# A change to a kernel

A Trainium2 kernel in Tile. Each change is traced through the code before it is run; then its result is given, and at the end why.

## The inputs

From the reference program:

~~~python
D_MODEL = 1024
BATCH = 1
SEQ = 512
DEPTH = 1
HEAD_DIM = 64
MOBA_HEADS = 8
MOBA_BLOCK = 256
MOBA_TOPK = 3
DSA_HEADS = 8
DSA_MAX_TOPK = 256
IDX_HEADS = 8
IDX_DIM = 64
N_GROUPS = 4
EXPERTS_PER_GROUP = 8
N_EXPERTS = N_GROUPS * EXPERTS_PER_GROUP
EXPERT_TOPK = 2
EXPERT_FF = 512
DISPATCH_BLOCK = 256
Q_CHUNK = 128
ROPE_THETA = 10000.0
RMS_EPS = 1e-6
NEG = -1e30
MOBA_WIDTH = MOBA_HEADS * HEAD_DIM
DSA_WIDTH = DSA_HEADS * HEAD_DIM
IDX_SCALE = (IDX_HEADS * IDX_DIM) ** -0.5
IN_SIZES = (MOBA_WIDTH,) * 3 + (DSA_WIDTH,) * 3 + (IDX_HEADS * IDX_DIM, IDX_DIM, IDX_HEADS, D_MODEL, D_MODEL)
IN_COLS = sum(IN_SIZES)
SPLIT_POINTS = tuple(int(v) for v in np.cumsum(IN_SIZES)[:-1])
kernel_name = "hybrid_moba_dsa_hier_moe_block"
_drawn_inputs = setup_inputs
def setup_inputs(seed: int = 0) -> dict:
    key = jax.random.key(seed)
    ks = jax.random.split(key, 16)
    nrm = jax.random.normal
    f32 = jnp.float32
    return {
        "x": nrm(ks[0], (BATCH, SEQ, D_MODEL), f32),
        "g_mix": 1.0 + 0.02 * nrm(ks[1], (DEPTH, D_MODEL), f32),
        "w_in": nrm(ks[2], (DEPTH, D_MODEL, IN_COLS), f32) * D_MODEL ** -0.5,
        "w_proj_a": nrm(ks[3], (DEPTH, MOBA_WIDTH, D_MODEL), f32) * MOBA_WIDTH ** -0.5,
        "w_proj_b": nrm(ks[4], (DEPTH, DSA_WIDTH, D_MODEL), f32) * DSA_WIDTH ** -0.5,
        "w_out": nrm(ks[5], (DEPTH, D_MODEL, D_MODEL), f32) * D_MODEL ** -0.5,
        "g_ffn": 1.0 + 0.02 * nrm(ks[6], (DEPTH, D_MODEL), f32),
        "w_group": nrm(ks[7], (DEPTH, D_MODEL, N_GROUPS), f32) * D_MODEL ** -0.5,
        "b_group": 0.01 * nrm(ks[8], (DEPTH, N_GROUPS), f32),
        "w_expert": nrm(ks[9], (DEPTH, D_MODEL, N_EXPERTS), f32) * D_MODEL ** -0.5,
        "b_expert": 0.01 * nrm(ks[10], (DEPTH, N_EXPERTS), f32),
        "w1": nrm(ks[11], (DEPTH, N_EXPERTS, D_MODEL, EXPERT_FF), f32) * D_MODEL ** -0.5,
        "w3": nrm(ks[12], (DEPTH, N_EXPERTS, D_MODEL, EXPERT_FF), f32) * D_MODEL ** -0.5,
        "w2": nrm(ks[13], (DEPTH, N_EXPERTS, EXPERT_FF, D_MODEL), f32) * EXPERT_FF ** -0.5,
        "g_final": 1.0 + 0.02 * nrm(ks[14], (D_MODEL,), f32),
    }
def setup_inputs(seed=0):
    import zlib
    import numpy as np
    out = dict(_drawn_inputs(seed))
    spreads = {}
    factors = {'g_mix': 2.706, 'b_group': 15.181, 'b_expert': 14.289, 'g_final': 8.255, 'g_ffn': 4.466}
    for name, (base, spread) in spreads.items():
        noise = np.random.default_rng([zlib.crc32(name.encode()), seed]).standard_normal(out[name].shape)
        drawn = base * np.exp(spread * noise) if base else spread * noise
        out[name] = __import__('jax').numpy.asarray(drawn.astype(out[name].dtype))
    for name, factor in factors.items():
        out[name] = (out[name] * factor).astype(out[name].dtype)
    return out
~~~

## The kernel

This version passes the check below. Parts that the changes do not touch are left out, as marked.

~~~python
import math
from contextlib import ExitStack
import numpy as np
import concourse.bass as bass
import concourse.tile as tile
from concourse import mybir
from concourse._compat import with_exitstack
F32 = mybir.dt.float32
F32R = mybir.dt.float32r
BF16 = mybir.dt.bfloat16
F16 = mybir.dt.float16
I32 = mybir.dt.int32
# ... lines 13 to 15 left out
AX = mybir.AxisListType
PSUM = bass.MemoryType.PSUM
P = 128
T = 512
D = 1024
NT = T // P
NK = D // P
DH = 64
NH = 8
TOPK = 128
NE = 32
NG = 4
# ... lines 28 to 34 stand in the diff
DROP = -3e38
# ... lines 36 to 42 stand in the diff
    def put(name, a):
        first = sum(p.shape[1] for p in parts)
        C_COLS[name] = (first, a.shape[1])
        parts.append(a.astype(np.float32))
    p = np.arange(P)[:, None]
    c = np.arange(P)[None, :]
    put("ident", (p == c) * 1.0)
    put("ones", np.ones((P, P)))
    put("slot", np.broadcast_to(np.arange(CAP)[None, :] - BIGPOS, (P, CAP)))
    put("iota", np.broadcast_to(np.arange(NE)[None, :], (P, NE)))
    put("tri", (p < c) * 1.0)
    return np.concatenate(parts, 1)
def _rope_block():
    inv = np.power(np.float32(10000.0), -np.arange(0, DH, 2, dtype=np.float32) / np.float32(DH))
    ang = np.arange(T, dtype=np.float32)[None, :] * inv.astype(np.float32)[:, None]
    cs = np.tile(np.repeat(np.cos(ang), 2, 0), (2, 1))
    sn = np.tile(np.stack([-np.sin(ang), np.sin(ang)], 1).reshape(DH, T), (2, 1))
    mask = np.zeros((P, T), np.float32)
    mask[:, T - P:] = np.where(np.arange(P)[None, :] <= np.arange(P)[:, None], 0.0, NEG)
    return np.stack([cs, sn, mask], 1).astype(np.float32)
CONST = _const_block()
ROPE = _rope_block()
# ... lines 65 to 67 left out
        "ga": 3656, "gb": 4680}
PAIRS = np.arange(DH).reshape(2, DH // 2).T.reshape(-1)
def _chunk_cols(name):
    base, n = BASE[name[:2]], int(name[2:])
    if name[0] in "qk":
        return (base + DH * (4 * n + np.arange(4))[:, None] + PAIRS[None, :]).reshape(-1)
    return base + CW * n + np.arange(CW)
PRIO = 500
# ... lines 76 to 82 stand in the diff
    def add(self, pool, n, prefix):
        self.idle += [(pool, f"{prefix}{i}") for i in range(n)]
    def get(self, shape, dtype, name):
        assert self.idle, name
        assert math.prod(shape[1:]) * mybir.dt.size(dtype) <= 8192, (name, shape)
        place = self.idle.pop(0)
        self.count += 1
        t = place[0].tile(shape, dtype, tag=place[1], name=f"{name}_{self.count}")
        self.held[id(t)] = (place, t)
        return t
    def free(self, *tiles):
# ... lines 94 to 101 stand in the diff
    sm = ctx.enter_context(tc.tile_pool(name="sm", bufs=2))
    big = ctx.enter_context(tc.tile_pool(name="big", bufs=1))
    pm = ctx.enter_context(tc.tile_pool(name="pm", bufs=3, space=PSUM))
    pa = ctx.enter_context(tc.tile_pool(name="pa", bufs=2, space=PSUM))
    pt_ = ctx.enter_context(tc.tile_pool(name="pt_", bufs=2, space=PSUM))
    pb = ctx.enter_context(tc.tile_pool(name="pb", bufs=1, space=PSUM))
    S = Slots()
    S.add(big, N_SLOTS, "s")
    first_half = ExitStack()
    wp, t2r = [first_half.enter_context(tc.tile_pool(name=n, bufs=1, side="right")) for n in ("wp", "t2r")]
    upto_heads = ExitStack()
    c1, t2p = [upto_heads.enter_context(tc.tile_pool(name=n, bufs=1)) for n in ("c1", "t2p")]
    temps = {"r": (t2r, 8), "e": (t2p, 4), "p": (t2p, 3)}
    def t2(shape, dtype=F32, name="t2", tag="r"):
        return temps[tag][0].tile(shape, dtype, tag=tag, name=name, bufs=temps[tag][1])
    def small(shape, name, dtype=F32):
        return sm.tile(shape, dtype, tag=name, name=name)
    def bank(name="mm"):
        return pm.tile([P, 512], F32, tag="mm", name=name)
    def split(hi, lo, raw, eng):
        act.copy(hi, raw)
        eng.tensor_tensor(lo, raw, hi.bitcast(F32), ALU.subtract)
    def halves_of(hi, lo, src, place=None):
        n = hi.shape[2]
        for a in range(0, NK, 4):
            raw = wp.tile([P, 4, n], F32, tag="raw", name="raw", bufs=N_RAW) if place is None else place[:, a:a + 4]
            sp.dma_start(out=raw, in_=src[:, a:a + 4])
            split(hi[:, a:a + 4], lo[:, a:a + 4], raw, pool if a else dve)
            yield
    def w_pair(n=CW):
        return [wp.tile([P, NK, n], F32R, tag=name, name=name, bufs=2) for name in ("wh", "wl")]
    def load_split(src, pair=None, place=None):
        hi, lo = pair or w_pair()
        for _ in halves_of(hi, lo, src, place):
            pass
        return hi, lo
    def load_w_out(n, place=None):
        return load_split(w_out[n], [S.get([P, NK, CW], F32R, h) for h in ("woh", "wol")], place)
    xg = cp.tile([P, NK], F32, name="xg")
    sp.dma_start(out=xg, in_=g_mix)
    raws = [S.get([P, NK, n], F32, "raw") for n in (P, CW)]
    wki = w_pair(P)
    load_ki = halves_of(*wki, w_ki, raws[0])
    xraw = [S.get([P, 4, T], F32, "xraw") for _ in range(2)]
    xh = [S.get([P, 4, T], F32R, "xh") for _ in range(2)]
    xl = [S.get([P, 4, T], F32R, "xl") for _ in range(2)]
# ... lines 148 to 153 left out
        sp.dma_start(out=r, in_=xT[:, k])
        act.activation(h, r, AF.Copy, scale=xg[:, k:k + 1])
# ... lines 156 to 160 left out
    cb = cp.tile([P, C_COLS["tri"][0]], F32, name="cb")
    sp.dma_start(out=cb, in_=const[:, :cb.shape[1]])
# ... lines 163 to 165 left out
    ident, ones = cst("ident"), cst("ones")
# ... lines 167 to 174 left out
    junk = S.get([P, 2, D], F32, "junk")
    for t in range(NT):
        xt = xtok[t // 2][:, t % 2]
        sp.dma_start(out=xt, in_=x[t * P:(t + 1) * P])
        act.activation(junk[:, t % 2], xt, AF.Square, accum_out=ssq[:, t:t + 1])
    sp.dma_start(out=rc, in_=rope)
# ... lines 181 to 186 left out
    def proj_T(w, col, ps, ks=range(NK)):
        hi, lo = w
# ... lines 189 to 209 left out
    def rope_of(ps, rows=P):
# ... lines 211 to 220 left out
        w, ps = chunk(name), []
# ... lines 222 to 233 left out
    def k_stack(name, ps):
        br, n = name[1], int(name[2])
# ... lines 236 to 238 left out
        ks = K[name[1:]] = S.get([P, 4, T], F32R, name)
# ... lines 240 to 249 left out
    def v_proj(name):
        v = V[name[1]] = S.get([P, NT, 512], F32, name)
        for n in range(2):
            hi, lo = chunk(f"{name}{n}")
            for t in range(NT):
                ps = bank()[:, :CW]
                sl = slice(t * P, (t + 1) * P)
# ... lines 257 to 263 left out
    Q, K, V = {}, {}, {}
# ... lines 265 to 270 left out
    ps_k = [pa.tile([P, 512], F32, tag="sc", name="ps_k") for _ in range(2)]
    run(proj_T(w_k0, 0, ps_k[0]))
    rps = pt_.tile([P, 512], F32, tag="tr", name="rps")
# ... lines 274 to 294 left out
    def idx_scores():
# ... lines 296 to 300 left out
        for heads, i in [(range(h, h + 4), i) for h in (0, 4) for i in range(1, NT)]:
            n = (i + 1) * P
            sc = bias_b[i]
# ... lines 304 to 315 left out
    def topk(i):
        sc = bias_b[i]
        for _ in range(TOPK // 8):
# ... lines 319 to 327 left out
    def attend(quad, work):
        br, n4 = quad[0], int(quad[1])
        qs, ks, klo, v = Q[quad], K[quad], K[br], V[br]
        bias_of = causal if br == "a" else sparse
        oh, ol = oT[br]
# ... lines 333 to 341 left out
                ps = pa.tile([P, 512], F32, tag="sc", name="ps")
# ... lines 343 to 352 left out
        def transposes(pr, i):
            n = (i + 1) * P
            pts[pr, i] = []
            for e in es.pop((pr, i)):
                tr = pt_.tile([P, 512], F32, tag="tr", name="tr")
# ... lines 358 to 362 left out
        def values(pr, i):
            if i == 0:
                ops[pr] = pb.tile([P, 512], F32, tag="o", name="ops")
# ... lines 366 to 387 left out
    def gate(w, b):
        ps = bank()
# ... lines 390 to 392 left out
        act.activation(g, g, AF.Tanh, scale=0.5)
# ... lines 394 to 401 left out
    def branch_out(wo, br, b):
        oh, ol = oT[br]
        py = bank()
# ... lines 405 to 431 left out
    def together(g1, g2, share):
        owed = 0.0
        for c in g1:
            yield c
            owed += share
            while owed >= 1:
                owed -= 1
                c = next(g2, None)
                if c is not None:
                    yield c
        yield from g2
    def pair_of_outputs():
        return S.get([P, 4, T], F32R, "oh"), S.get([P, 4, T], F32R, "ol")
    def others():
        yield from qk("qi0")
        yield from together(qk("qi1", "qa1", "ka1"), idx_scores(), RATIO)
        yield "a1"
        yield from v_proj("vb")
        yield from qk("qb0", "kb0")
        yield "b0"
        yield from merge_a()
        S.free(*oT["a"])
        yield from qk("qb1", "kb1")
        yield "b1"
        yield from gates_b()
        yield "end"
# ... lines 458 to 463 left out
    S.free(K["a"], V["a"])
# ... lines 465 to 469 left out
    x2 = []
    def x2t(t):
        return x2[t // 2][:, t % 2]
    for t in range(NT):
        if t % 2 == 0:
            x2.append(S.get([P, 2, D], F32, "x2"))
        sp.dma_start(out=x2t(t), in_=x[t * P:(t + 1) * P])
    run_to(work, "b1")
    attend("b1", work)
    run_to(work, "end")
# ... lines 480 to 524 stand in the diff
            ws.append(load_w_out(2))
            raw3 = wp.tile([P, NK, CW], F32, tag="wh", name="raw3", bufs=2)
            sp.dma_start(out=raw3, in_=w_out[3])
            fetch(len(S.idle))
        for b in range(2):
            c = 2 * n + b
            g, py = gb[c], None
            gen = branch_out(wo, "b", b)
# ... lines 533 to 537 left out
            dve.scalar_tensor_tensor(g, g, 1.0, py, ALU.add, ALU.mult)
            m = ma[c // 4][:, c % 4]
            dve.tensor_tensor(m, m, g, ALU.add)
            for t in range(NT):
                mv, h, l = m[:, t * P:(t + 1) * P], mt[t][:, 0, c], mt[t][:, 1, c]
                act.activation(h, mv, AF.Copy, scale=0.5)
                dve.scalar_tensor_tensor(l, mv, 0.5, h.bitcast(F32), ALU.mult, ALU.subtract)
    S.free(*oT["b"], *ma)
    ws.append([S.get([P, NK, CW], F32R, h) for h in ("woh", "wol")])
    for a in range(0, NK, 4):
        hi, lo = [w[:, a:a + 4] for w in ws[3]]
        split(hi, lo, raw3[:, a:a + 4], pool if a else dve)
# ... lines 550 to 561 stand in the diff
    for k in range(NK):
        dve.tensor_scalar(wr[:, k], wr[:, k], gfk[:, k:k + 1], 1.0 / H2, ALU.mult, ALU.mult)
    def x2_chunk(n, t, between={}):
        hi, lo = ws[n]
        ps = bank()[:, :CW]
        for k in range(NK):
            for f, *args in between.get(k, ()):
                f(*args)
            a = mt[t][:, 0, k]
            pe.matmul(ps, a, hi[:, k], start=k == 0, stop=False)
            pe.matmul(ps, a, lo[:, k], start=False, stop=False)
            pe.matmul(ps, mt[t][:, 1, k], hi[:, k], start=False, stop=k == NK - 1)
        o = x2t(t)[:, n * CW:(n + 1) * CW]
        dve.tensor_tensor(o, ps, o, ALU.add)
# ... lines 576 to 584 stand in the diff
    ssp, pre = cp.tile([P, NT, 4], F32, name="ssp"), cp.tile([P, NT], F32, name="pre")
    zero = t2([P, NT * NL], name="zero", tag="gsel")
    dve.memset(zero, 0.0)
    pe.matmul(lps[:, :NT * NL], ident, zero, start=True, stop=False, skip_group_check=True)
    seq = [(n, t) for n in range(2) for t in range(NT)] + [(n, t) for t in range(NT) for n in (2, 3)]
    xts = {}
    def turn(n, t):
        xc = x2t(t)[:, n * CW:(n + 1) * CW]
        tr = pa.tile([P, 512], F32, tag="sc", name="xtr")
        for k in range(2):
            pe.transpose(tr[:, k * P:(k + 1) * P], xc[:, k * P:(k + 1) * P], ident)
        a = P + 2 * P * (seq.index((n, t)) % 2)
        xs = xts[n, t] = misc[:, a:a + 2 * P].rearrange("p (k q) -> p k q", k=2)
        act.copy(xs, tr[:, :CW].rearrange("p (k q) -> p k q", k=2))
        junk = t2([P, CW], name="junk", tag="gsel")
        act.activation(junk, xc, AF.Square, accum_out=ssp[:, t, n:n + 1])
        if n == 2:
            dve.tensor_reduce(pre[:, t:t + 1], ssp[:, t, 0:3], AX.X, ALU.add)
            dve.tensor_scalar(pre[:, t:t + 1], pre[:, t:t + 1], 1.0 / (D * H2 * H2), EPS / (H2 * H2), ALU.mult, ALU.add)
        if n == 3:
            r = rs2[:, t:t + 1]
            dve.scalar_tensor_tensor(r, ssp[:, t, 3:4], 1.0 / (D * H2 * H2), pre[:, t:t + 1], ALU.mult, ALU.add)
            pool.tensor_tensor(r, r, half[:, 0:1], ALU.pow)
    def logits(n, t):
        xs = xts.pop((n, t))
        for k in range(2):
            pe.matmul(lps[:, t * NL:(t + 1) * NL], xs[:, k], wr[:, 2 * n + k], start=False, stop=n + k == 4,
                      skip_group_check=True)
    routes = {}
    def route(t):
        lg = small([P, NL], "lg")
        dve.scalar_tensor_tensor(lg, lps[:, t * NL:(t + 1) * NL], rs2[:, t:t + 1], br, ALU.mult, ALU.add)
        gv, gi = small([P, 8], "gv"), small([P, 8], "gi", U32)
        dve.max(gv, lg[:, :8])
        dve.max_index(gi, gv, lg[:, :8])
        pen = small([P, NG], "pen")
        dve.tensor_scalar(pen, iota[:, :NG], gi[:, 0:1], NEG, ALU.not_equal, ALU.mult)
        el = lg[:, 8:]
        eg = el.rearrange("p (g e) -> p g e", g=NG)
        dve.tensor_tensor(eg, eg, pen.unsqueeze(2).to_broadcast([P, NG, EPG]), ALU.add)
        ev_, ei = small([P, 8], "ev"), small([P, 8], "ei", U32)
        dve.max(ev_, el)
# ... lines 627 to 643 stand in the diff
        dve.tensor_scalar(d4, lg[:, :NG], gv[:, 0:1], None, ALU.subtract)
        act.activation(d4, d4, AF.Exp, accum_out=gs)
        e2 = small([P, 1], "e2")
        dve.tensor_tensor(e2, ev_[:, 1:2], ev_[:, 0:1], ALU.subtract)
        act.activation(e2, e2, AF.Exp)
        g1, g2 = small([P, 1], "g1"), small([P, 1], "g2")
        dve.scalar_tensor_tensor(g1, e2, 1.0, gs, ALU.add, ALU.mult)
        dve.reciprocal(g1, g1)
        dve.tensor_tensor(g2, g1, e2, ALU.mult)
        ef = small([P, 1], "ef")
        dve.tensor_copy(ef, ei[:, 1:2])
# ... lines 655 to 691 stand in the diff
            fetch(len(S.idle))
        if (n, t) == seq[-1]:
            in_order.enter_context(tc.manual_schedule(engines={mybir.EngineType.PE, mybir.EngineType.DVE}))
            x2_chunk(n, t, {3: [(turn, n - 1, t)], 6: [(logits, n - 1, t)]})
        else:
            x2_chunk(n, t)
        if n < 2 and t == NT - 1:
            S.free(*ws[n])
            fetch(2 - n)
        if n == 3:
            S.free(mt[t])
            if t % 2 == 0:
                fetch(1)
        if (n, t) not in seq[-2:]:
            turn(n, t)
            logits(n, t)
            if n == 3:
                route(t)
                place(t)
                gates(t)
                h2_parts(t)
        if n == 2 and t == NT - 1:
# ... lines 714 to 951 stand in the diff
    def pk(a, nk):
        return np.ascontiguousarray(a.reshape(nk, P, -1).transpose(1, 0, 2))
# ... lines 954 to 959 stand in the diff
        "w_ch": np.stack([pk(w_in[:, _chunk_cols(n)], NK) for n in CHUNKS]),
# ... lines 961 to 973 stand in the diff
    import concourse.tile as _tile
    from concourse import mybir as _mybir
    from concourse.bass_utils import run_bass_kernel_spmd as _run
    nc = _bacc.Bacc("TRN2", target_bir_lowering=False, num_devices=1)
    laid = host_layout(inputs)
    arrays, args = {}, []
    for name in ORDER:
        a = laid[name]
        arrays[f"in_{name}_dram"] = a
        args.append(nc.dram_tensor(f"in_{name}_dram", a.shape, _mybir.dt.from_np(a.dtype), kind="ExternalInput").ap())
    args.append(nc.dram_tensor("out_0_dram", (T, D), F32, kind="ExternalOutput").ap())
    with _tile.TileContext(nc, schedule_with_timeline_sim=True) as tc:
        layer_kernel(tc, *args)
    r = _run(nc, [arrays], core_ids=[0])
    return r.results[0]["out_0_dram"].reshape(1, T, D)
~~~

## The check

Each version is built for the chip and then run in the instruction-level simulator with its race detector on. The run must end, and the outputs must be finite and agree with the reference within bounds. A version can fail by a data race, a semaphore race, a deadlock, NaN or inf, wrong values, a read of memory that it has not written, or a refusal by the build. The simulator fills memory that was never written with NaN and refuses most reads of bytes that still belong to an earlier tile. Tile gives a tile its slot at its first write; tiles of one tag take their slots in the order in which the code first writes them, while other ready work may be reordered; a deadlock over slots is found when the kernel is built.

## Change 1, to the kernel above

~~~diff
--- before.py
+++ after.py
@@ -28,7 +28,10 @@
 EPG = 8
 NL = 40
 FF = 512
-CAP = 64
+CAP = 32
+QE = 4
+NQ = NE // QE
+PIECES = 24
 CW = 256
 EPS = 1e-6
 NEG = -1e30
@@ -36,7 +39,6 @@
 BIGPOS = 1048576.0
 IDX_SCALE = (8 * 64) ** -0.5
 H2 = 1024.0
-LAST_COLS = ((0, 512), (512, 768), (768, 1024))
 C_COLS = {}
 def _const_block():
     parts = []
@@ -76,7 +78,7 @@
 SHARE = {"a0": (9.1, 4.4), "a1": (10.2, 3.4), "b0": (15.8, 6.3), "b1": (5, 3.7)}
 RATIO = 0.55
 N_RAW = 3
-N_SLOTS, N_LEFT, N_RIGHT = 14, 3, 7
+N_SLOTS, N_LEFT, N_RIGHT = 14, 3, 4
 class Slots:
     def __init__(self):
         self.idle, self.held, self.count = [], {}, 0
@@ -94,8 +96,8 @@
         for t in tiles:
             self.idle.append(self.held.pop(id(t))[0])
 @with_exitstack
-def layer_kernel(ctx: ExitStack, tc: tile.TileContext, xT, x, w_ki, w_ch, w_ab, w_out, g_mix, g_ffn8, g_ffnk, g_fin, w_r, b_r,
-                 w1, w3, w2, const, rope, out):
+def layer_kernel(ctx: ExitStack, tc: tile.TileContext, xT, x, w_ki, w_ch, w_ab, w_out, g_mix, g_ffnk, g_fin, w_r, b_r,
+                 w_e, const, rope, out):
     nc = tc.nc
     pe, act, dve, pool, sp = nc.tensor, nc.scalar, nc.vector, nc.gpsimd, nc.sync
     cp = ctx.enter_context(tc.tile_pool(name="cp", bufs=1))
@@ -480,45 +482,31 @@
     S.free(K["b"], V["b"], *xh, *xl)
     upto_heads.close()
     S.add(ctx.enter_context(tc.tile_pool(name="more0", bufs=1, reuse_waits="tile")), N_LEFT, "m0")
-    def halves():
-        for e in range(0, NE, 2):
-            for m in range(3):
-                for part in range(len(LAST_COLS) if m == 2 and e == NE - 2 else 2):
-                    for s in range(2):
-                        yield e + s, m, part
-    todo = list(halves())
-    gfn = []
-    have = {}
-    def load_half(dst, src, part, by_columns=False):
-        if by_columns:
-            c0, c1 = LAST_COLS[part]
-            src = src.rearrange("(p k) f -> p k f", p=P)[:, :, c0:c1]
-            sp.dma_start(out=dst[:, :4 * (c1 - c0)].rearrange("p (k f) -> p k f", k=4), in_=src)
-        else:
-            src = src.rearrange("(p k) f -> p (k f)", p=P)
-            sp.dma_start(out=dst, in_=src[:, part * 2048:(part + 1) * 2048])
+    todo = [(q, i) for q in range(NQ) for i in range(PIECES)]
+    gfn, have, kept = [], {}, [2]
     def fetch(n):
         for _ in range(n):
-            if not todo or len(S.idle) < 2 and len(todo) == 6 or not S.idle:
+            if not todo or len(S.idle) <= kept[0] * (todo[0][0] == NQ - 1):
                 return
-            e, m, part = todo.pop(0)
-            if (e, m, part) == (NE - 2, 2, 0):
+            if todo[0] == (NQ - 1, PIECES - 4) and not gfn:
                 gfn.append(S.get([P, D], F32, "gfn"))
                 sp.dma_start(out=gfn[0], in_=g_fin)
-            t = S.get([P, 2048], F32, "we")
-            load_half(t, (w1, w3, w2)[m][e], part, m == 2 and e >= NE - 2)
-            have[e, m, part] = t
-    def spend(e, m, part):
-        S.free(have.pop((e, m, part)))
+                if not S.idle:
+                    return
+            q, i = todo.pop(0)
+            have[q, i] = S.get([P, QE * FF], F32, "we")
+            sp.dma_start(out=have[q, i], in_=w_e[q, i])
+    def spend(q, i):
+        S.free(have.pop((q, i)))
         fetch(1)
     mt = [S.get([P, 2, NK, P], F32R, "mt") for _ in range(NT)]
     ws = [load_w_out(n) for n in range(2)]
     br = cp.tile([P, NL], F32, name="br")
     gfk = cp.tile([P, NK], F32, name="gfk")
     gf8 = cp.tile([P, NK], F32, name="gf8")
-    for dst, src in ((br, b_r), (gfk, g_ffnk), (gf8, g_ffn8)):
+    for dst, src in ((br, b_r), (gfk, g_ffnk)):
         sp.dma_start(out=dst, in_=src)
-    dve.tensor_scalar(gf8, gf8, 1.0 / H2, None, ALU.mult)
+    dve.tensor_scalar(gf8, gfk, 1.0 / H2, None, ALU.mult)
     for n in range(4):
         wo = wbs[n] if n < 2 else branch_w(1, n)
         if n == 3:
@@ -550,12 +538,12 @@
     in_order.close()
     first_half.close()
     tb = ctx.enter_context(tc.tile_pool(name="tb", bufs=1, side="right", reuse_waits="tile"))
-    temps.update({n: (tb, b) for n, b in (("sel", 1), ("gsel", 1), ("selT", 1), ("silu", 1), ("xs", 1))})
+    temps.update({n: (tb, b) for n, b in (("sel", 1), ("gsel", 1), ("selT", 1), ("silu", 2), ("hT", 2), ("xs", 1), ("y", 3))})
     S.add(ctx.enter_context(tc.tile_pool(name="more1", bufs=1, side="right", reuse_waits="tile")), N_RIGHT, "m1")
     ordered = ExitStack()
     ordered.enter_context(tc.manual_schedule(engines={mybir.EngineType.SP}))
     wr = t2([P, NK, NL], name="wr", tag="silu")
-    misc = t2([P, 5 * P], name="misc", tag="xs")
+    misc = t2([P, 5 * P], name="misc", tag="y")
     tri = misc[:, 0:P]
     sp.dma_start(out=tri, in_=const[:, C_COLS["tri"][0]:])
     sp.dma_start(out=wr, in_=w_r)
@@ -576,9 +564,8 @@
     E = {}
     G = cp.tile([P, NT, NE], F32, name="G")
     pos = cp.tile([P, NT, NE], F32, name="pos")
-    ecum = cp.tile([P, NE], F32, name="ecum")
+    ecum = cp.tile([P, 2, NE], F32, name="ecum")
     rs2 = cp.tile([P, NT], F32, name="rs2")
-    dve.memset(ecum, 0.0)
     iota = cst("iota")
     h2 = []
     lps = pb.tile([P, 512], F32, tag="o", name="lps")
@@ -627,17 +614,18 @@
         dve.max_index(ei, ev_, el)
         o1 = small([P, NE], "o1")
         dve.tensor_scalar(o1, iota, ei[:, 0:1], None, ALU.is_equal)
-        E[t] = small([P, NE], "E")
+        E[t] = sm.tile([P, NE], F32, tag=f"E{t % 2}", name="E")
         dve.scalar_tensor_tensor(E[t], iota, ei[:, 1:2], o1, ALU.is_equal, ALU.add)
         routes[t] = lg, gv, ev_, ei, o1
     def place(t):
         pps = pt_.tile([P, 512], F32, tag="tr", name="pps")
-        pe.matmul(pps[:, :NE], tri, E[t], start=True, stop=t == 0)
-        if t > 0:
-            pe.matmul(pps[:, :NE], ones, ecum, start=False, stop=True)
+        pe.matmul(pps[:, :NE], tri, E[t], start=True, stop=t % 2 == 0)
+        if t % 2:
+            pe.matmul(pps[:, :NE], ones, E[t - 1], start=False, stop=True)
         dve.scalar_tensor_tensor(pos[:, t], E[t], -BIGPOS, pps[:, :NE], ALU.mult, ALU.add)
         one_hot(sel[:, t:t + 1], 0, t, 1)
-        dve.tensor_tensor(ecum, ecum, E[t], ALU.add)
+        if t % 2:
+            dve.tensor_tensor(ecum[:, t // 2], E[t - 1], E[t], ALU.add)
     def gates(t):
         lg, gv, ev_, ei, o1 = routes.pop(t)
         d4, gs = small([P, NG], "d4"), small([P, 1], "gs")
@@ -655,37 +643,37 @@
         dve.tensor_scalar(G[:, t], iota, ef, g2, ALU.is_equal, ALU.mult)
         dve.scalar_tensor_tensor(G[:, t], o1, g1, G[:, t], ALU.mult, ALU.add)
     def h2_parts(t):
-        hv = x2t(t).rearrange("p (q k) -> p q k", k=NK)
-        ho, lo = [h2[t // 2][:, t % 2, part].rearrange("p k q -> p q k") for part in range(2)]
-        for a in (0, 64):
-            q, r = slice(a, a + 64), rs2[:, t:t + 1]
+        hv = x2t(t).rearrange("p (k q) -> p k q", k=NK)
+        ho, lo = [h2[t // 2][:, t % 2, part] for part in range(2)]
+        for a in (0, 4):
+            q, r = slice(a, a + 4), rs2[:, t:t + 1]
             act.activation(ho[:, q], hv[:, q], AF.Copy, scale=r)
             if a and t >= NT - 2:
                 dve.scalar_tensor_tensor(lo[:, q], hv[:, q], r, ho[:, q], ALU.mult, ALU.subtract)
             else:
-                f = t2([P, 64, NK], name="f", tag="selT")
+                f = t2([P, 4, P], name="f", tag="selT")
                 act.activation(f, hv[:, q], AF.Copy, scale=r)
                 pool.tensor_tensor(lo[:, q], f, ho[:, q], ALU.subtract)
     fetch(len(S.idle))
     slot = cst("slot")
-    def one_hot(dst, e, t0, nt):
-        dve.tensor_tensor(dst, slot.unsqueeze(1).unsqueeze(1).to_broadcast([P, nt, 2, CAP]),
-                          pos[:, t0:t0 + nt, e:e + 2].unsqueeze(3).to_broadcast([P, nt, 2, CAP]), ALU.is_equal)
-    def gather_block(ps, sel, width, t, ks):
+    def one_hot(dst, e, t0, nt, pos=pos):
+        dve.tensor_tensor(dst, slot.unsqueeze(1).unsqueeze(1).to_broadcast([P, nt, QE, CAP]),
+                          pos[:, t0:t0 + nt, e:e + QE].unsqueeze(3).to_broadcast([P, nt, QE, CAP]), ALU.is_equal)
+    def gather_block(ps, sel, t, ks):
+        sv = sel[:, t].rearrange("p e s -> p (e s)")
         for b, k in enumerate(ks):
-            o = ps[:, b * width:(b + 1) * width]
-            pe.matmul(o, h2[t // 2][:, t % 2, 0, k], sel, start=t + b == 0, stop=False, skip_group_check=True)
-            pe.matmul(o, h2[t // 2][:, t % 2, 1, k], sel, start=False, stop=t == NT - 1, skip_group_check=True)
-    def gather(xs, sel):
-        w = xs.shape[2]
-        per = 512 // w
-        for a in range(0, NK, per):
-            ps = bank("gps")
-            for t in range(NT):
-                gather_block(ps, sel[:, t], w, t, range(a, a + per))
-            dve.tensor_tensor(xs[:, a:a + per], ps.rearrange("p (k s) -> p k s", k=per),
-                              gf8[:, a:a + per].unsqueeze(2).to_broadcast([P, per, w]), ALU.mult)
-    sel = t2([P, NT, 2, CAP], F16, name="sel", tag="sel")
+            o = ps[:, b * P:(b + 1) * P]
+            pe.matmul(o, h2[t // 2][:, t % 2, 0, k], sv, start=t % 2 + b == 0, stop=False, skip_group_check=True)
+            pe.matmul(o, h2[t // 2][:, t % 2, 1, k], sv, start=False, stop=t % 2 == 1, skip_group_check=True)
+    def scale_out(xs, ps, h, a):
+        dve.tensor_tensor(xs[:, a:a + 4, h], ps.rearrange("p (k s) -> p k s", k=4),
+                          gf8[:, a:a + 4].unsqueeze(2).to_broadcast([P, 4, P]), ALU.mult)
+    def gather(xs, sel, h, a):
+        ps = bank("gps")
+        for t in (2 * h, 2 * h + 1):
+            gather_block(ps, sel, t, range(a, a + 4))
+        scale_out(xs, ps, h, a)
+    sel = t2([P, NT, QE, CAP], F16, name="sel", tag="sel")
     for n, t in seq:
         if n == 2 and t % 2 == 0:
             h2.append(S.get([P, 2, 2, NK, P], F16, "h2"))
@@ -714,238 +702,210 @@
             S.free(*ws[2])
             fetch(2)
     S.free(*ws[3])
-    pair0 = [bank("gps") for _ in range(2)]
-    def gather_pair0(t):
+    xs = t2([P, NK, 2, P], name="xs", tag="xs")
+    def up(m, k, hs, ps, xs, w):
+        for h in hs:
+            for e in range(QE):
+                pe.matmul(ps[h][CAP * e:CAP * (e + 1)], xs[:, k, h, CAP * e:CAP * (e + 1)], w[:, e * FF:(e + 1) * FF],
+                          start=k == 0, stop=k == NK - 1)
+    def down(k, ys, hT, w):
+        for h in range(2):
+            for e in range(QE):
+                pe.matmul(ys[h][CAP * e:CAP * (e + 1)], hT[h][:, k, CAP * e:CAP * (e + 1)], w[:, e * FF:(e + 1) * FF],
+                          start=k == 0, stop=k == 3)
+    def two(pool_, tag, name):
+        return [pool_.tile([P, 512], F32, tag=tag, name=name) for _ in range(2)]
+    def transposed(gsel):
+        tr = bank("gtr")
+        for t in range(NT):
+            pe.transpose(tr[:, t * P:(t + 1) * P], gsel[:, t], ident)
+        selT = t2([P, T], F32R, name="selT", tag="selT")
+        gate = small([P, 2], "gate")
+        dve.tensor_scalar(selT, tr, 0.0, None, ALU.not_equal)
+        dve.tensor_reduce(gate, tr.rearrange("p (h t) -> p h t", h=2), AX.X, ALU.max)
+        return selT, gate
+    def gated(sel, G):
+        gsel = t2([P, NT, QE, CAP], name="gsel", tag="gsel")
         for a in range(2):
-            gather_block(pair0[a], sel[:, t].rearrange("p e s -> p (e s)"), P, t, range(4 * a, 4 * a + 4))
-    def keep_warm(n):
-        ps = pa.tile([P, 512], F32, tag="sc", name="idle")
-        for _ in range(n):
-            pe.matmul(ps, h2[0][:, 0, 0, 0], h2[0][:, 0, 0, 0:4], start=True, stop=True)
-    gather_pair0(0)
+            dve.tensor_tensor(gsel[:, 2 * a:2 * a + 2], sel[:, 2 * a:2 * a + 2],
+                              G[:, 2 * a:2 * a + 2].unsqueeze(3).to_broadcast([P, 2, QE, CAP]), ALU.mult)
+        return transposed(gsel.rearrange("p t e s -> p t (e s)"))
+    def silu_of(h1):
+        out = []
+        for h in range(2):
+            out.append(t2([P, FF], name="silu", tag="silu"))
+            act.activation(out[h], h1[h], AF.Silu)
+        return out
+    def hidden(a, h3, gate):
+        for h in range(2):
+            dve.scalar_tensor_tensor(a[h], a[h], gate[:, h:h + 1], h3[h], ALU.mult, ALU.mult)
+    def hidden_T(a, h):
+        tr = bank("htr")
+        for k in range(4):
+            pe.transpose(tr[:, k * P:(k + 1) * P], a[h][:, k * P:(k + 1) * P], ident)
+        hT = t2([P, 4, P], name="hT", tag="hT")
+        act.copy(hT, tr.rearrange("p (k s) -> p k s", k=4))
+        return hT
+    def parts_of(ys):
+        out = []
+        for h in range(2):
+            y = t2([P, 2, 512], F32R, name="y", tag="y")
+            split(y[:, 0], y[:, 1], ys[h], dve)
+            out.append(y)
+        return out
+    def combine(selT, y, c, t):
+        ps = bank("cps")
+        sl = selT[:, t * P:(t + 1) * P]
+        pe.matmul(ps, sl, y[t // 2][:, 0], start=True, stop=False)
+        pe.matmul(ps, sl, y[t // 2][:, 1], start=False, stop=True)
+        o = x2t(t)[:, c * 512:(c + 1) * 512]
+        dve.tensor_tensor(o, ps, o, ALU.add)
+    def rest_of_tokens():
+        own = t2([P, 1024], name="own", tag="y")
+        n = NT * NE
+        pe_, ge_, tmp = [own[:, a * n:(a + 1) * n].rearrange("p (t e) -> p t e", t=NT) for a in range(3)]
+        sel = own[:, 3 * n:3 * n + NT * P // 2].bitcast(F16).rearrange("p (t e s) -> p t e s", t=NT, e=QE)
+        xs = S.get([P, NK, 2, P], F32, "xsr")
+        dve.tensor_copy(pe_, pos)
+        dve.tensor_copy(ge_, G)
+        with tc.For_i(0, NQ, 1) as qv:
+            def weights(i):
+                w = S.get([P, QE * FF], F32, "wf")
+                sp.dma_start(out=w, in_=w_e[bass.ds(qv, 1), i].rearrange("q p c -> p (q c)"))
+                return w
+            for r in range(1, 2 * P // CAP):
+                dve.tensor_scalar(pe_[:, :, :QE], pe_[:, :, :QE], float(CAP), None, ALU.subtract)
+                one_hot(sel, 0, 0, NT, pe_)
+                for h in range(2):
+                    for a in (0, 4):
+                        gather(xs, sel, h, a)
+                selT, gate = gated(sel, ge_[:, :, :QE])
+                hs = []
+                for m in range(2):
+                    hs.append(two(pa, "sc", "h1") if m == 0 else two(pt_, "tr", "h3"))
+                    for k in range(NK):
+                        w = weights(NK * m + k)
+                        up(m, k, range(2), hs[m], xs, w)
+                        S.free(w)
+                a = silu_of(hs[0])
+                hidden(a, hs[1], gate)
+                hT = [hidden_T(a, h) for h in range(2)]
+                for c in range(2):
+                    ys = two(pa, "sc", "y0") if c == 0 else two(pt_, "tr", "y1")
+                    for k in range(4):
+                        w = weights(2 * NK + 4 * c + k)
+                        down(k, ys, hT, w)
+                        S.free(w)
+                    y = parts_of(ys)
+                    for t in range(NT):
+                        combine(selT, y, c, t)
+            for v in (pe_, ge_):
+                dve.tensor_copy(tmp[:, :, :NE - QE], v[:, :, QE:])
+                dve.tensor_copy(v[:, :, :NE - QE], tmp[:, :, :NE - QE])
+        S.free(xs)
+    def use(q, i, f, *args):
+        f(*args, have[q, i])
+        spend(q, i)
+    for a in (0, 4):
+        gather(xs, sel, 0, a)
     turn(3, NT - 1)
-    gather_pair0(1)
     logits(3, NT - 1)
     route(NT - 1)
-    gather_pair0(2)
-    keep_warm(5)
-    h2_parts(NT - 1)
-    place(NT - 1)
-    gather_pair0(3)
+    h1 = two(pa, "sc", "h1")
+    for k in range(NK):
+        up(0, k, (0,), h1, xs, have[0, k])
+        if k == 5:
+            h2_parts(NT - 1)
+            place(NT - 1)
+    for a in (0, 4):
+        gather(xs, sel, 1, a)
     in_order.close()
     gates(NT - 1)
     fetch(len(S.idle))
-    xs = t2([P, NK, P], name="xs", tag="xs")
-    for k in range(NK):
-        o = pair0[k // 4][:, k % 4 * P:(k % 4 + 1) * P]
-        if k % 2:
-            dve.tensor_scalar(xs[:, k], o, gf8[:, k:k + 1], None, ALU.mult)
-        else:
-            act.activation(xs[:, k], o, AF.Copy, scale=gf8[:, k:k + 1])
     cps = pt_.tile([P, 512], F32, tag="tr", name="cps")
-    pe.matmul(cps[:, :NE], ones, ecum, start=True, stop=True)
+    pe.matmul(cps[:, :2 * NE], ones, ecum.rearrange("p h e -> p (h e)"), start=True, stop=True)
     cmax = cp.tile([P, 1], F32, name="cmax")
-    dve.tensor_reduce(cmax, cps[:, :NE], AX.X, ALU.max)
+    dve.tensor_reduce(cmax, cps[:, :2 * NE], AX.X, ALU.max)
     cint = cp.tile([P, 1], I32, name="cint")
     dve.tensor_copy(cint, cmax)
-    def mlp_up(m, xs, weights, spent, ne=2):
-        ps = pa.tile([P, 512], F32, tag="sc", name=f"h{m}")
-        for part in range(2):
-            for k in range(4):
-                for s in range(ne):
-                    pe.matmul(ps[CAP * s:CAP * s + CAP], xs[:, 4 * part + k, CAP * s:CAP * s + CAP],
-                              weights(s, m, part)[:, k * FF:(k + 1) * FF], start=part + k == 0, stop=part + k == 4)
-            for s in range(ne):
-                spent(s, m, part)
-        return ps
-    def hidden(h1, h3, gate, rows):
-        a = t2([P, FF], name="silu", tag="silu")
-        act.activation(a[:rows], h1[:rows], AF.Silu)
-        dve.scalar_tensor_tensor(a[:rows], a[:rows], gate[:rows], h3[:rows], ALU.mult, ALU.mult)
-        return a
-    def hidden_T(a, rows):
-        tr = pt_.tile([P, 512], F32, tag="tr", name="htr")
-        av = a.rearrange("s (p k) -> s p k", k=4)
-        for k in range(4):
-            pe.transpose(tr[:, k * rows:(k + 1) * rows], av[:rows, :, k], ident[:rows, :rows])
-        hT = t2([P, 4, rows], name="hT", tag="silu")
-        act.copy(hT, tr[:, :4 * rows].rearrange("p (k s) -> p k s", k=4))
-        return hT
-    def mlp_down(hT, weights, spent, ne=2):
-        ys = [pa.tile([P, 512], F32, tag="sc", name=f"y{hf}") for hf in range(2)]
-        for part in range(2):
-            for hf in range(2):
-                for k in range(2):
-                    for s in range(ne):
-                        c = k * D + hf * 512
-                        pe.matmul(ys[hf][CAP * s:CAP * s + CAP], hT[:, 2 * part + k, CAP * s:CAP * s + CAP],
-                                  weights(s, 2, part)[:, c:c + 512], start=part + k == 0, stop=part + k == 2)
-            for s in range(ne):
-                spent(s, 2, part)
-        return ys
-    def combine_block(selT, y, c0, c1, t):
-        ps = bank("cps")[:, :c1 - c0]
-        sl = selT[:, t * P:(t + 1) * P]
-        if len(y) == 1:
-            pe.matmul(ps, sl.bitcast(F32), y[0], start=True, stop=True)
-        else:
-            pe.matmul(ps, sl, y[0], start=True, stop=False)
-            pe.matmul(ps, sl, y[1], start=False, stop=True)
-        o = x2t(t)[:, c0:c1]
-        dve.tensor_tensor(o, ps, o, ALU.add)
-    def parts_of(ys, rows):
-        for n in range(4):
-            y = t2([P, 2, CW], F32R, name="y", tag=("gsel", "silu")[n % 2])
-            split(y[:rows, 0], y[:rows, 1], ys[n // 2][:rows, n % 2 * CW:(n % 2 + 1) * CW], dve)
-            yield n, y[:rows]
-    def combine(selT, n, y):
-        for a in range(2):
-            ps = bank("cps")
-            for b in range(2):
-                t, o = 2 * a + b, ps[:, b * CW:(b + 1) * CW]
-                sl = selT[:, t * P:(t + 1) * P]
-                pe.matmul(o, sl, y[:, 0], start=b == 0, stop=False, skip_group_check=True)
-                pe.matmul(o, sl, y[:, 1], start=False, stop=b == 1, skip_group_check=True)
-            o = x2[a][:, :, n * CW:(n + 1) * CW]
-            dve.tensor_tensor(o, ps.rearrange("p (t c) -> p t c", t=2), o, ALU.add)
-    def transposed(gsel, width):
-        tr = pt_.tile([P, 512], F32, tag="tr", name="gtr")
-        for t in range(NT):
-            pe.transpose(tr[:width, t * P:(t + 1) * P], gsel[:, t], ident)
-        selT = t2([P, T], F32R, name="selT", tag="selT")
-        gate = small([P, 1], "gate")
-        dve.tensor_scalar(selT[:width], tr[:width], 0.0, None, ALU.not_equal)
-        dve.tensor_reduce(gate[:width], tr[:width], AX.X, ALU.max)
-        return selT[:width], gate
-    def rest_of_tokens():
-        own = S.get([P, 2048], F32, "own")
-        ecur, pe_, ge_, oh = [own[:, a:a + n] for a, n in ((0, 1), (8, NT), (16, NT), (32, NE))]
-        tmp = own[:, 64:64 + NT * NE].rearrange("p (t e) -> p t e", t=NT)
-        xs = own[:, 512:1024].rearrange("p (k s) -> p k s", k=NK)
-        sel = own[:, 1024:1024 + NT * CAP // 2].bitcast(F16).rearrange("p (t s) -> p t s", t=NT)
-        dve.memset(ecur, 0.0)
-        with tc.For_i(0, NE, 1) as ev:
-            dve.tensor_scalar(oh, iota, ecur, None, ALU.is_equal)
-            ohb = oh.unsqueeze(1).to_broadcast([P, NT, NE])
-            dve.tensor_tensor(tmp, pos, ohb, ALU.mult)
-            dve.tensor_reduce(pe_, tmp, AX.X, ALU.add)
-            dve.tensor_tensor(tmp, G, ohb, ALU.mult)
-            dve.tensor_reduce(ge_, tmp, AX.X, ALU.add)
-            dve.tensor_scalar(ecur, ecur, 1.0, None, ALU.add)
-            wt = {}
-            def weights(s, m, part):
-                if (m, part) not in wt:
-                    wt[m, part] = S.get([P, 2048], F32, "wf")
-                    src = (w1, w3, w2)[m].rearrange("e (p k) f -> e p (k f)", p=P)
-                    sp.dma_start(out=wt[m, part], in_=src[bass.ds(ev, 1), :, part * 2048:(part + 1) * 2048].rearrange(
-                        "e p c -> p (e c)"))
-                return wt[m, part]
-            def spent(s, m, part):
-                S.free(wt.pop((m, part)))
-            for r in range(1, T // CAP):
-                dve.tensor_scalar(pe_, pe_, float(CAP), None, ALU.subtract)
-                dve.tensor_tensor(sel, slot.unsqueeze(1).to_broadcast([P, NT, CAP]),
-                                  pe_.unsqueeze(2).to_broadcast([P, NT, CAP]), ALU.is_equal)
-                gather(xs, sel)
-                gsel = t2([P, NT, CAP], name="fgsel", tag="gsel")
-                dve.tensor_tensor(gsel, sel, ge_.unsqueeze(2).to_broadcast([P, NT, CAP]), ALU.mult)
-                selT, gate = transposed(gsel, CAP)
-                hT = hidden_T(hidden(*[mlp_up(m, xs, weights, spent, 1) for m in range(2)], gate, CAP), CAP)
-                for n, y in parts_of(mlp_down(hT, weights, spent, 1), CAP):
-                    combine(selT, n, y)
-        S.free(own)
-    def scale_out(xs, ps, a):
-        dve.tensor_tensor(xs[:, a:a + 4], ps.rearrange("p (k s) -> p k s", k=4),
-                          gf8[:, a:a + 4].unsqueeze(2).to_broadcast([P, 4, P]), ALU.mult)
-    last = NE // 2 - 1
+    last = NQ - 1
     in_order.enter_context(tc.manual_schedule(engines={mybir.EngineType.PE}))
-    for pr in range(last + 1):
-        e0 = 2 * pr
-        if pr == last:
+    waiting = []
+    for q in range(NQ):
+        if q == last:
+            for f in waiting:
+                f()
+            waiting = []
             in_order.close()
             ordered.close()
             rv = nc.values_load(cint[0:1, 0:1], min_val=0, max_val=T)
             with tc.If(rv > CAP):
                 rest_of_tokens()
-        def weights(s, m, part):
-            return have[e0 + s, m, part]
-        def spent(s, m, part):
-            spend(e0 + s, m, part)
-        gsel = t2([P, NT, 2, CAP], name="gsel", tag="gsel")
-        for a in range(2):
-            dve.tensor_tensor(gsel[:, 2 * a:2 * a + 2], sel[:, 2 * a:2 * a + 2],
-                              G[:, 2 * a:2 * a + 2, e0:e0 + 2].unsqueeze(3).to_broadcast([P, 2, 2, CAP]), ALU.mult)
-        h1 = mlp_up(0, xs, weights, spent)
-        selT, gate = transposed(gsel.rearrange("p t e s -> p t (e s)"), P)
-        h3 = mlp_up(1, xs, weights, spent)
-        hid = hidden(h1, h3, gate, P)
-        if pr == last:
-            hT = hidden_T(hid, P)
+            kept[0] = 0
+            fetch(len(S.idle))
+        if q > 0:
+            h1 = two(pa, "sc", "h1")
+        for k in range(NK):
+            use(q, k, up, 0, k, (1,) if q == 0 else range(2), h1, xs)
+            if k and waiting:
+                waiting.pop(0)()
+        for f in waiting:
+            f()
+        a = silu_of(h1)
+        selT, gate = gated(sel, G[:, :, QE * q:QE * (q + 1)])
+        h3 = two(pt_, "tr", "h3")
+        for k in range(NK):
+            use(q, NK + k, up, 1, k, range(2), h3, xs)
+        hidden(a, h3, gate)
+        if q < last:
+            sel = t2([P, NT, QE, CAP], F16, name="sel", tag="sel")
+            for t in range(0, NT, 2):
+                one_hot(sel[:, t:t + 2], QE * (q + 1), t, 2)
+            xs = t2([P, NK, 2, P], name="xs", tag="xs")
+            for b in (0, 4):
+                gather(xs, sel, 0, b)
+        hT = [hidden_T(a, h) for h in range(2)]
+        if q < last:
+            for b in (0, 4):
+                gather(xs, sel, 1, b)
+        ys = two(pa, "sc", "y0")
+        for k in range(4):
+            use(q, 2 * NK + k, down, k, ys, hT)
+        y = parts_of(ys)
+        if q == last:
             break
-        sel = t2([P, NT, 2, CAP], F16, name="sel", tag="sel")
-        for t in range(0, NT, 2):
-            one_hot(sel[:, t:t + 2], e0 + 2, t, 2)
-        sv = sel.rearrange("p t e s -> p t (e s)")
-        xs = t2([P, NK, P], name="xs", tag="xs")
-        gps = bank("gps"), pb.tile([P, 512], F32, tag="o", name="gps")
-        for t in range(NT):
-            gather_block(gps[0], sv[:, t], P, t, range(4))
-        scale_out(xs, gps[0], 0)
-        hT = hidden_T(hid, P)
-        for t in range(2):
-            gather_block(gps[1], sv[:, t], P, t, range(4, 8))
-        for n, y in parts_of(mlp_down(hT, weights, spent), P):
-            combine(selT, n, y)
-            if n < 2:
-                gather_block(gps[1], sv[:, 2 + n], P, 2 + n, range(4, 8))
-        scale_out(xs, gps[1], 4)
-    fc = LAST_COLS[0][1]
-    half_sum, mid_sum, last_sum = [[ssp[:, t, n:n + 1] for t in range(NT)] for n in range(3)]
+        ys = two(pt_, "tr", "y1")
+        for k in range(4):
+            use(q, 2 * NK + 4 + k, down, k, ys, hT)
+            if k:
+                combine(selT, y, 0, k - 1)
+        combine(selT, y, 0, NT - 1)
+        y = parts_of(ys)
+        waiting = [lambda t=t, y=y, selT=selT: combine(selT, y, 1, t) for t in range(NT)]
     fo = [S.get([P, D], F32, "fo") for _ in range(NT)]
-    ys = [pool_.tile([P, 512], F32, tag=tag, name="y") for pool_, tag in ((pa, "sc"), (pa, "sc"), (pb, "o"))]
-    for part, (c0, c1) in enumerate(LAST_COLS):
-        w = c1 - c0
-        ps = ys[part][:, :w]
-        for k in range(4):
-            for s in range(2):
-                pe.matmul(ps[CAP * s:CAP * s + CAP], hT[:, k, CAP * s:CAP * s + CAP],
-                          weights(s, 2, part)[:, k * w:(k + 1) * w], start=k == 0, stop=k == 3)
-        for s in range(2):
-            spent(s, 2, part)
-    y = []
-    for part, (c0, c1) in enumerate(LAST_COLS):
-        if part == 2:
-            yf = S.get([P, c1 - c0], F32, "yl")
-            act.copy(yf, ys[part][:, :c1 - c0])
-            y.append([yf])
-            continue
-        pair = S.get([P, 2, c1 - c0], F32R, "yl")
-        split(pair[:, 0], pair[:, 1], ys[part][:, :c1 - c0], dve)
-        y.append([pair[:, 0], pair[:, 1]])
-    def last_block(part, t):
-        c0, c1 = LAST_COLS[part]
-        xt = x2t(t)[:, c0:c1]
-        combine_block(selT, y[part], c0, c1, t)
+    def squares(t, c):
         junk = t2([P, 512], name="junk", tag="gsel")
-        sums = (half_sum, mid_sum, last_sum)[part][t]
-        act.activation(junk[:, :c1 - c0], xt, AF.Square, scale=D ** -0.5, accum_out=sums)
-        if part == 0:
-            dve.tensor_scalar(sums, sums, EPS, None, ALU.add)
-            pool.tensor_tensor(fo[t][:, c0:c1], xt, gfn[0][:, c0:c1], ALU.mult)
-        if part == 1:
-            dve.tensor_tensor(half_sum[t], sums, half_sum[t], ALU.add)
-    for part in range(2):
-        for t in range(NT):
-            last_block(part, t)
+        act.activation(junk, x2t(t)[:, c * 512:(c + 1) * 512], AF.Square, scale=D ** -0.5, accum_out=ssp[:, t, c:c + 1])
+    def first_half(t):
+        combine(selT, y, 0, t)
+        squares(t, 0)
+        dve.tensor_scalar(ssp[:, t, 0:1], ssp[:, t, 0:1], EPS, None, ALU.add)
+        pool.tensor_tensor(fo[t][:, :512], x2t(t)[:, :512], gfn[0][:, :512], ALU.mult)
+    ys = two(pt_, "tr", "y1")
+    for k in range(4):
+        use(q, 2 * NK + 4 + k, down, k, ys, hT)
+        first_half(k)
+    y = parts_of(ys)
     for t in range(NT):
-        last_block(2, t)
+        combine(selT, y, 1, t)
+        squares(t, 1)
         r = small([P, 1], "fin")
-        pool.tensor_tensor(r, last_sum[t], half_sum[t], ALU.add)
+        pool.tensor_tensor(r, ssp[:, t, 1:2], ssp[:, t, 0:1], ALU.add)
         pool.tensor_tensor(r, r, half[:, 0:1], ALU.pow)
-        act.activation(fo[t][:, :fc], fo[t][:, :fc], AF.Copy, scale=r)
-        sp.dma_start(out=out[t * P:(t + 1) * P, :fc], in_=fo[t][:, :fc])
-        dve.scalar_tensor_tensor(fo[t][:, fc:], x2t(t)[:, fc:], r, gfn[0][:, fc:], ALU.mult, ALU.mult)
-        sp.dma_start(out=out[t * P:(t + 1) * P, fc:], in_=fo[t][:, fc:])
+        act.activation(fo[t][:, :512], fo[t][:, :512], AF.Copy, scale=r)
+        sp.dma_start(out=out[t * P:(t + 1) * P, :512], in_=fo[t][:, :512])
+        dve.scalar_tensor_tensor(fo[t][:, 512:], x2t(t)[:, 512:], r, gfn[0][:, 512:], ALU.mult, ALU.mult)
+        sp.dma_start(out=out[t * P:(t + 1) * P, 512:], in_=fo[t][:, 512:])
 def host_layout(inputs):
     f = {k: np.asarray(v) for k, v in inputs.items()}
     w_in = f["w_in"][0]
@@ -954,6 +914,10 @@
     ki = np.zeros((D, P), np.float32)
     ki[:, :DH] = w_in[:, BASE["ki"] + PAIRS]
     ki[:, DH:DH + NH] = w_in[:, BASE["wi"]:BASE["wi"] + NH]
+    w_e = np.empty((NQ, PIECES, P, QE, FF), np.float32)
+    for m, n in enumerate(("w1", "w3")):
+        w_e[:, NK * m:NK * (m + 1)] = f[n][0].reshape(NQ, QE, NK, P, FF).transpose(0, 2, 3, 1, 4)
+    w_e[:, 2 * NK:] = f["w2"][0].reshape(NQ, QE, 4, P, 2, 512).transpose(0, 4, 2, 3, 1, 5).reshape(NQ, NK, P, QE, FF)
     ab = np.stack([np.stack([pk(f[n][0][:, c * CW:(c + 1) * CW], 4) for c in range(4)]) for n in ("w_proj_a", "w_proj_b")])
     return {
         "xT": pk(f["x"][0].T, NK), "x": f["x"][0], "w_ki": pk(ki, NK),
@@ -961,13 +925,13 @@
         "w_ab": ab, "w_out": np.stack([pk(f["w_out"][0][:, c * CW:(c + 1) * CW], NK) for c in range(4)]),
         "g_mix": np.ascontiguousarray(f["g_mix"][0].reshape(NK, P).T),
         "g_ffnk": np.ascontiguousarray(f["g_ffn"][0].reshape(NK, P).T),
-        "g_ffn8": f["g_ffn"][0].reshape(P, NK).copy(), "g_fin": np.broadcast_to(f["g_final"], (P, D)).copy(),
+        "g_fin": np.broadcast_to(f["g_final"], (P, D)).copy(),
         "w_r": pk(np.concatenate([f["w_group"][0], np.zeros((D, 4), np.float32), f["w_expert"][0]], 1), NK),
         "b_r": np.broadcast_to(np.concatenate([f["b_group"][0], np.full(4, NEG, np.float32), f["b_expert"][0]]),
                                (P, NL)).copy(),
-        "w1": f["w1"][0], "w3": f["w3"][0], "w2": f["w2"][0], "const": CONST, "rope": ROPE,
+        "w_e": w_e.reshape(NQ, PIECES, P, QE * FF), "const": CONST, "rope": ROPE,
     }
-ORDER = ["xT", "x", "w_ki", "w_ch", "w_ab", "w_out", "g_mix", "g_ffn8", "g_ffnk", "g_fin", "w_r", "b_r", "w1", "w3", "w2", "const",
+ORDER = ["xT", "x", "w_ki", "w_ch", "w_ab", "w_out", "g_mix", "g_ffnk", "g_fin", "w_r", "b_r", "w_e", "const",
          "rope"]
 def kernel(**inputs):
     import concourse.bacc as _bacc
~~~

### Trace

1. Hunks in order.
- Constants: `CAP` 64→32, `QE = 4`, `NQ = 8`, `PIECES = 24`; `N_RIGHT` 7→4; `LAST_COLS` gone.
- Signature: `w1, w3, w2, g_ffn8` become `w_e`; `gf8` derives from `gfk`.
- `fetch`/`spend` keyed by `(q, i)`, with `kept`.
- `tb` tags: `silu` 2, `hT` 2, `y` 3; `misc` moves to tag `y`.
- `ecum` becomes `[P, 2, NE]`; `E` uses tags `E0`, `E1`; ranks restart at each token half.
- `h2` takes feature order `(k q)`; `one_hot`, `gather_block`, `gather` widen to four experts.
- The expert loop, the fallback loop and the tail are rewritten over `pa`, `pt_`, `pm`.
- Host layout builds `w_e`.

2. Do feature orders agree? `hv` is now `"p (k q) -> p k q"`, so feature is 128k+q, and q becomes the partition after the gather. `w_e[:, NK*m:...]` reshapes w1 to (8,4,8,128,512) and transposes by (0,2,3,1,4): piece k, partition p holds row 128k+p for four experts. `g_ffnk` is g[128k+p], and `gfk` is only read, never overwritten. For w2, (8,4,4,128,2,512) by (0,4,2,3,1,5) gives piece 16+4c+k with row 128k+p, columns 512c onward. `hidden_T` transposes columns k*P.., so its partition is the same row. All three orders match.

3. Ranks. t=0: tri·E[0]. t=1: tri·E[1] + ones·E[0]. t=2 starts afresh, and t=3 adds E[2]. Can E[2] be overwritten by E[3]? They have different tags, E0 and E1, each with two buffers. `pos` is rank−BIGPOS where chosen and `slot` is c−BIGPOS, exact in fp32. `ecum[:, 0]` is written at t=1 and `ecum[:, 1]` at t=3, so both are written before the 64-column `ones` matmul. No memset is needed.

4. `gather_block` puts four k blocks of 128 columns in one bank. `start` is true once, at t%2=0 and b=0. Under the zero-region rule of the Trainium skill (PSUM), that clears the bank's bits; later blocks overwrite where clear and add afterwards. t=2h+1 adds to all. Correct for h=0 (t 0,1) and h=1 (t 2,3).

5. `up`: outputs at partitions 0, 32, 64, 96, 512 fp32 each, one bank. Do four groups with `start` at k=0 erase each other? Each is exactly one quadrant, and the cleared region is bank × written quadrants. The TensorE page of the Trainium skill gives 0/32/64/96 as legal tile starts. Stationary is [128,32], moving [128,512], both fp32. `down` has the same form with k 0..3. These are column tiles from the same full row span, not different row tiles, so sharing a bank is allowed.

6. Slots of `S`: 14+3+4=21. `x2` takes 2 and `h2` takes 2, leaving 17. During the x2 sequence: after (1,3) two are freed and one fetched, so one is idle for `h2` at (2,0). (3,0) frees `mt[0]` and fetches; (3,1) frees `mt[1]` without fetching, so (2,2) finds a slot. At the end `mt[3]` and `ws[3]` are idle: 3 idle, 14 pieces held. `have[0, 0..7]` and later 8..13 exist before `fetch(len(S.idle))`.

7. Fallback reserve. At q=6, 17 pieces of q=6 are held; seven spends fetch 17..23. Next, fetching (7,0) needs more than two idle. At q=7, 15 pieces are held and 2 slots idle. `rest_of_tokens` takes `xsr` (8*2*128*4 = 8192 bytes) and one weight at a time: exactly 2. After it, `kept[0] = 0` and (7,15), (7,16) load. Spends 0,1,2 load 17,18,19; spend 3 finds todo (7,20), takes `gfn`, and has no idle slot, so returns; spends 4..7 load 20..23. By the break, 20 spends are done, four pieces and `gfn` are held, 12 are idle, and `fo` needs 4. `gfn` precedes its read.

8. Tag `y`, three buffers. `misc` (2560 bytes) holds one until `logits(3, 3)` and `place(3)`, both issued before the first `parts_of`. q=0: y0 takes two, and y1 needs two more; the y0 pair is finished by `combine(selT, y, 0, NT - 1)`, issued before `parts_of(ys)`. The y1 combines run at k=1..4 of the next q, before the next `parts_of` and before `selT` (one buffer) is rewritten. In the fallback `own` (4096 bytes) keeps one throughout, and 28 `y` tiles pass through the other two. Would a rotation block on `own`? Slots come from a free pool, so two free ones suffice: each pair's combines are issued before the next pair. At q=last `waiting` is flushed before `own`.

9. Other single buffers. `sel` is replaced after `gated` has read it; `xs` after `up(1, ...)` for all k. `silu` has two: `wr` occupies one until the last logits, done before the first `silu_of`. `hT` has two, released after `down`. `zero`, `junk`, `gsel` share one in turn.

10. PSUM tiles. `h1` in `pa` is drained by `silu_of` before y0; `h3` in `pt_` by `hidden` before y1. At q=0 `h1[0]` is filled first, then `h1[1]` with (1,), consuming `xs[:, :, 1]` after both gathers. `place(3)` at k=5 takes `pt_`; its E[3] comes from `route`, earlier on DVE. No cycle under the PE/DVE manual order: `scale_out` for h=1 follows `place`. `hidden` and `split` each have one PSUM tensor input, the limit for VectorE.

11. Fallback arithmetic: own columns 0..383 for three [4,32] arrays, 384..639 for fp16 `sel`, inside 1024. r runs 1..7, covering ranks 32..255, the largest possible in 256 tokens. Only `:QE` columns are decremented, then all columns shift by four through `tmp`, whose read part was just written. The DMA index is `[ds(qv,1), i]`, shape [1,128,2048], folded to [128,2048].

12. Space: `tb` is 1024+2048+2048+4096+4096+8192+12288 = 33792, was 11264; slots shrink by 24576, so the late phase falls by 2048. In `cp`, `ecum` +128 is offset by `slot` −128; `sm` grows about 256 bytes. The early-phase total cannot be formed from the printed lines.

13. Names: `def first_half` rebinds the ExitStack name after its `close()`. In `one_hot`, the default `pos` is bound after the tile exists. `ORDER` matches the new signature: g_mix, g_ffnk, g_fin, w_r, b_r, w_e, const, rope. The tail: `EPS` is added to `ssp[:, t, 0]`, then the second sum, then the power; columns 0..511 use `fo` already multiplied by `gfn`. Consistent.

14. Weighing: no fault was found. The riskiest access is the `y` tag while `own` is live, closed by both pairs' `combine` calls preceding the next `parts_of`; next is the two-slot reserve, closed by `len(S.idle) <= kept[0] * (todo[0][0] == NQ - 1)`. Residual risks are a slot deadlock in the branch and the small early growth of `sm`. The forecast is a pass.

Verdict before the run: it passes the check (chance of passing: 77 in 100).

### Result

The version passed the check. It also gave the right result on a Trainium2 chip.

## Why change 1 passed

A near version deadlocked:

~~~text
DeadlockException: Deadlock detected!
Tile sel_4910 (needed by I-4911, InstTensorTensor from kernel.py::660) is waiting for a slot of tag 'sel' (without tag= or offset=, a tile's tag is its name) of pool 'tb' (bufs=1); all of that tag's slots are held by sel_3881.
Tile xs_4585 (needed by I-4603, InstTensorTensor from kernel.py::669) is waiting for a slot of tag 'xs' (without tag= or offset=, a tile's tag is its name) of pool 'tb' (bufs=1); all of that tag's slots are held by misc_3848.
Tile we_66_4766 (needed by I-4767, InstDMACopy from kernel.py::498) is waiting for a slot of tag 'm02' of pool 'more0' (bufs=1); all of that tag's slots are held by we_45_3782.
[cut]
~~~

From that version to this one:

~~~diff
--- before.py
+++ after.py
@@ -544,5 +544,5 @@
     ordered.enter_context(tc.manual_schedule(engines={mybir.EngineType.SP}))
     wr = t2([P, NK, NL], name="wr", tag="silu")
-    misc = t2([P, 5 * P], name="misc", tag="xs")
+    misc = t2([P, 5 * P], name="misc", tag="y")
     tri = misc[:, 0:P]
     sp.dma_start(out=tri, in_=const[:, C_COLS["tri"][0]:])
~~~

The easiest place to break is the scratch tile `misc`. It holds `tri` and the transposed chunks until `turn(3, NT - 1)`, `logits(3, NT - 1)` and `place(NT - 1)`. The new code calls `gather(xs, sel, 0, a)` ahead of all three, so the first write of `xs`, by `scale_out` on VectorE, comes while `misc` is live.

In the passing version, `misc = t2([P, 5 * P], name="misc", tag="y")` takes one of three `y` buffers. Real `y` tiles first appear in `parts_of`, after `place(NT - 1)`.

The near version used `tag="xs"`, which has one buffer. Its message says `xs_4585`, needed by I-4603, waits for `misc_3848`. I-4603 comes from line 669, which by the hunk header is the `dve.tensor_tensor` in `scale_out`. `misc` cannot be released before `place(NT - 1)` has read `tri`. That matmul needs `E[3]`, which `route(NT - 1)` writes on VectorE. `in_order` has PE and DVE under `manual_schedule`, so `route` stays behind the blocked `scale_out`, and the circle closes. The waits for `sel_4910` and `we_66_4766` are likely consequences.

The message states that the only `xs` slot is still held by `misc_3848`. That a slot stays held until its tile's last access is Tile's release rule and is not printed in the message. The fixed order comes from the code.

The trace in hindsight. Step 8 decided it: `misc` lives until `logits(3, 3)` and `place(3)`, "both issued before the first `parts_of`". Steps 9 and 10 add the lifetimes of `xs` and the order of `place(3)` after `route`. The counts hold on recounting: 21 slots, 14 pieces held, 15 pieces at q=7, 28 `y` tiles, 33792 and 11264 bytes.

Step 14 ranked `y` beside `own` as riskiest, while the near version shows that the tag of `misc` decides. The trace never asked what the old tag would have done.

The result settles the build doubts: slot deadlock, the two-slot reserve and the growth of `sm`. Whether the `rest_of_tokens` branch executed in the runs is not printed. Step 8's free-slot reasoning leaned on how Tile hands out slots.

To carry over. When a change moves the first write of a single-buffer tag earlier, list every later access of any scratch tile sharing that tag. Check whether one of them depends on work queued behind that first write on an engine held in manual order.
